# A change to a kernel

A Trainium2 kernel in raw Bass. Each change is traced through the code before it is run; then its result is given, and at the end why.

## The inputs

From the reference program:

~~~python
D_MODEL = 1024
BATCH = 1
SEQ = 256
DEPTH = 2
N_A_LAYERS = DEPTH // 2
N_B_LAYERS = DEPTH - N_A_LAYERS
LRU_WIDTH = D_MODEL * 3 // 2
LRU_BLOCKS = 16
LRU_BLOCK_W = LRU_WIDTH // LRU_BLOCKS
CONV_WIDTH = 4
LRU_C = 8.0
N_Q_HEADS = 16
N_KV_HEADS = 2
GROUP = N_Q_HEADS // N_KV_HEADS
HEAD_DIM = 64
ATT_WIDTH = N_Q_HEADS * HEAD_DIM
WINDOW = 128
BLOCK = 128
EPS = 1e-6
DEPTH_2 = 1
N_HEADS_MOBA = 8
N_HEADS_SB = 8
D_MOBA = N_HEADS_MOBA * HEAD_DIM
D_SB = N_HEADS_SB * HEAD_DIM
MOBA_BLOCK = 256
MOBA_TOP_K = 3
Q_CHUNK = 128
ROPE_THETA = 500000.0
ROPE_DIM = HEAD_DIM // 4
D_FF = 2816
FFN_RES = 0.5
D_IN = 3 * D_MOBA + 3 * D_SB + 2 * D_MODEL
NEG = -1e30
_drawn_inputs = setup_inputs
def setup_inputs(seed=0):
    out = dict(first_inputs(seed))
    for name, value in second_inputs(seed + 1).items():
        if name != "x":
            out[name + "_2"] = value
    return out
def setup_inputs(seed=0):
    import zlib
    import numpy as np
    out = dict(_drawn_inputs(seed))
    spreads = {}
    factors = {'a_norm_g': 5.197,
     'a_gate_r_b': 8.0,
     'a_gate_i_b': 8.0,
     'kv_norm_g': 8.0,
     'k_norm_g': 8.0,
     'b_norm_g': 8.0,
     'q_norm_g': 8.0,
     'sinks': 41.343,
     'ffn1_norm_2': 21.744,
     'mix_norm_2': 21.824,
     'b_gate_2': 200.0,
     'ffn2_norm_2': 23.864}
    for name, (base, spread) in spreads.items():
        noise = np.random.default_rng([zlib.crc32(name.encode()), seed]).standard_normal(out[name].shape)
        drawn = base * np.exp(spread * noise) if base else spread * noise
        out[name] = __import__('jax').numpy.asarray(drawn.astype(out[name].dtype))
    for name, factor in factors.items():
        out[name] = (out[name] * factor).astype(out[name].dtype)
    return out
~~~

## The kernel

This version passes the check below. Parts that the changes do not touch are left out, as marked.

~~~python
from contextlib import ExitStack
import numpy as np
import concourse.bass as bass
from concourse import mybir
F32 = mybir.dt.float32
F32R = mybir.dt.float32r
I32 = mybir.dt.int32
ACT = mybir.ActivationFunctionType
ALU = mybir.AluOpType
AX = mybir.AxisListType
P = 128
T = 256
TB = T // P
D = 1024
KD = D // P
LRU = 1536
LT = LRU // P
# ... lines 18 to 24 left out
DFF = 2816
FT = DFF // P
EPS = 1e-6
SCALE = HD ** -0.5
FFN_RES = 0.5
# ... lines 30 to 38 left out
HALF = 4 * T
RING = 4
# ... lines 41 to 44 left out
C_X, C_G, C_AO, C_KV, C_Q, C_BG, C_BO, C_F1, C_D1 = 0, 6, 12, 18, 19, 23, 27, 31, 53
C_MIX, C_BR, C_WO, C_F2, C_D2, C_END = 64, 84, 88, 92, 114, 125
H_RI = [8, 14, 16, 18]
def half_of(chunk):
    return 2 * chunk + 2 * sum(h <= 2 * chunk + 2 * g for g, h in enumerate(H_RI))
CONV_W, CONV_B, BR, BI, LAM = 0, 48, 60, 72, 84
# ... lines 51 to 62 left out
STICK_FILL = [1, 2, 2, 1, 1, 2, 1, 1, 2, 1, 0, 2, 0]
def fill(counts, first, r):
    return range(first + sum(counts[:r]), first + sum(counts[:r + 1]))
# ... lines 66 to 68 left out
    return 3 if n == 3 else 6 + n % 2
def score_bank(n):
    return (0, 1, 5, 7)[n % 4] if n < NQ else n % 2
POOL_SUMS = []
DVE_SUMS = [1, 2, 3, 4]
MERGED = [(0, 1), (1, 1), (2, 2), (4, 2), (6, 2)]
WARM = (8, 3)
TOKEN_BANKS = [(0, 0), (0, 1), (1, 0), (1, 1)]
def ffn_two(n, j, u):
    return ((3, 1), (2, 0))[j][u] if n == 0 and j < 2 else 2 - 2 * (j % 2) + u
def ffn_parts(n, j, u):
    return n * FT + 2 * j + u + 1
def gate_bank(c):
    return (4, 5, 7)[c % 3]
def mix_bank(c):
    return 7 if c == 6 else 4 + c % 2
def constants():
    c = np.zeros((P, N_CONST), np.float32)
    p = np.arange(P)[:, None]
    j = np.arange(P)[None, :]
    c[:, IDENT:IDENT + P] = p == j
    c[:, TRI:TRI + P] = p >= j
    k = np.arange(T)[None, :]
    dist = P + p - k
# ... lines 93 to 99 left out
def build(nc, I, out):
    ctx = ExitStack()
    with ctx:
        def sb(name, shape, dt=F32):
            return ctx.enter_context(nc.sbuf_tensor(name, shape, dt))
        def sem(name):
            return ctx.enter_context(nc.semaphore(name))
        stage = sb("stage", [P, 2, 2, HALF])
        w_hi = sb("w_hi", [P, RING, HALF], F32R)
        w_lo = sb("w_lo", [P, RING, HALF], F32R)
        gate_st = sb("gate_st", [P, 2, 2, GATE_COLS])
        xres = sb("xres", [P, KD, T])
        acts = sb("acts", [P, 30, 2, T], F32R)
        a_hi, a_lo = acts[:, :, 0, :], acts[:, :, 1, :]
        arena = sb("arena", [P, 62, T])
        rows_n = sb("rows_n", [KD, P])
        rows_a = sb("rows_a", [ROWS_A, P])
        rows_b = sb("rows_b", [ROWS_B, P])
        par_n = sb("par_n", [P, KD])
# ... lines 119 to 144 left out
        two = [ctx.enter_context(nc.psum_tensor(f"bank{2 * b}", [P, 2, 512], F32)) for b in range(4)]
        bank = [two[b // 2][:, b % 2, :] for b in range(8)]
# ... lines 147 to 149 left out
        SQ, XNF = 24, 32
# ... lines 151 to 154 left out
        x_in, con_in = [sem(f"x_in{tb}") for tb in range(TB)], sem("con_in")
        xs_a, xs_d, xt_done, w_first, w_first_hi, ms_part = (
            sem(n) for n in ("xs_a", "xs_d", "xt_done", "w_first", "w_first_hi", "ms_part"))
        rows_n_in, rows_a_in, rows_b_in = sem("rows_n_in"), sem("rows_a_in"), sem("rows_b_in")
        pos_in, sink_in, id_in = sem("pos_in"), sem("sink_in"), sem("id_in")
        stage_in = [sem(f"stage_in{q}") for q in range(4)]
        gate_in = [sem("gate_in0"), sem("gate_in1")]
        set_done = sem("set_done")
        hi_done, w_done, ring_free = sem("hi_done"), sem("w_done"), sem("ring_free")
        acc_done, x_ready, sq_ready, ms_ready = sem("acc_done"), sem("x_ready"), sem("sq_ready"), sem("ms_ready")
        std_ready, rstd_ready, rb_ready, rb_sb = sem("std_ready"), sem("rstd_ready"), sem("rb_ready"), sem("rb_sb")
        xn_ready, xh_ready, xl_ready = sem("xn_ready"), sem("xh_ready"), sem("xl_ready")
        xh_second = sem("xh_second")
        par_t, par_ready, lam_e, lam_step, lam_ready = (
            sem(n) for n in ("par_t", "par_ready", "lam_e", "lam_step", "lam_ready"))
        conv_b, conv_s, conv_x, xbh, xbl = sem("conv_b"), sem("conv_s"), sem("conv_x"), sem("xbh"), sem("xbl")
        ri_sig = sem("ri_sig")
        lru_a, lru_t, lru_aa, lru_m, lru_s, lru_bx, lru_b, lru_h, lru_silu = (
            sem(n) for n in ("lru_a", "lru_t", "lru_aa", "lru_m", "lru_s", "lru_bx", "lru_b", "lru_h", "lru_silu"))
        gate_raw, y_f, y_hi, y_lo = sem("gate_raw"), sem("y_f"), sem("y_hi"), sem("y_lo")
        qg_ready, sink_col = sem("qg_ready"), sem("sink_col")
        hn_inv = sem("hn_inv")
        v_raw, tok_raw = sem("v_raw"), sem("tok_raw")
        sq_add, sq_sum, sq_half = sem("sq_add"), sem("sq_sum"), sem("sq_half")
        q_raw, hn_sq, hn_sum, hn_std, hn_tok, hn_turn, hn_done = (
            sem(n) for n in ("q_raw", "hn_sq", "hn_sum", "hn_std", "hn_tok", "hn_turn", "hn_done"))
        bias_ready, s_done, s_max, s_neg, p_exp, den_inv, p_norm, p_last, t_done, t_out, o_done, o_out = (
            sem(n) for n in ("bias_ready", "s_done", "s_max", "s_neg", "p_exp", "den_inv", "p_norm", "p_last",
                             "t_done", "t_out", "o_done", "o_out"))
        ff_g, ff_u, m_val = sem("ff_g"), sem("ff_u"), sem("m_val")
        ff_low, ff_add = sem("ff_low"), sem("ff_add")
        silu_b, gate_up, yb_f, yb_hi, yb_lo = (sem(n) for n in ("silu_b", "gate_up", "yb_f", "yb_hi", "yb_lo"))
        ff_silu, ff_f, ff_hi, ff_lo = sem("ff_silu"), sem("ff_f"), sem("ff_hi"), sem("ff_lo")
        trig_s, trig_r, trig_abs, trig_ready = sem("trig_s"), sem("trig_r"), sem("trig_abs"), sem("trig_ready")
        m_raw, rope_a, rope_done = sem("m_raw"), sem("rope_a"), sem("rope_done")
        rope_turn, rope_out = sem("rope_turn"), sem("rope_out")
        z_done, z_sb, sb_abs, sb_exp, sb_ln, sp_done, c_done, d_done, w_exp = (
            sem(n) for n in ("z_done", "z_sb", "sb_abs", "sb_exp", "sb_ln", "sp_done", "c_done", "d_done", "w_exp"))
        sp_hi, sp_lo, tri_in = sem("sp_hi"), sem("sp_lo"), sem("tri_in")
        ym_hi, ym_lo, g_sig = sem("ym_hi"), sem("ym_lo"), sem("g_sig")
        br_done, mg_a, mg_b, mg_f, mg_hi, mg_lo = (
            sem(n) for n in ("br_done", "mg_a", "mg_b", "mg_f", "mg_hi", "mg_lo"))
        fin_acc, fin_sq, fin_g, fin_bias, fin_std, fin_inv = (
            sem(n) for n in ("fin_acc", "fin_sq", "fin_g", "fin_bias", "fin_std", "fin_inv"))
        fin_gain_in, fin_a, fin_d, out_done = sem("fin_gain_in"), sem("fin_a"), sem("fin_d"), sem("out_done")
        def source(n):
# ... lines 201 to 203 left out
            chunk = next(c for c in range(C_END) if half_of(c) == n - n % 2)
# ... lines 205 to 207 left out
        def wide(t3):
            return t3.rearrange("p t n -> p (t n)")
# ... lines 210 to 226 left out
        def stick_two(n):
            two_parts = acts[:, 16 + 2 * (n % 2):18 + 2 * (n % 2), :, :].rearrange("p k s t -> p (k s t)")
            return two_parts[:, 0:SC], two_parts[:, SC:2 * SC]
        tri, all_ones = acts[:, 24, 0, 0:P], acts[:, 24, 0, P:T]
# ... lines 231 to 238 left out
        def head_cols(n):
            return slice(8 * n, 8 * n + (4 if n == 0 else 8))
        k_twice = tiles(45, 2)
        ident = con[:, IDENT:IDENT + P]
        GAINS = [par_n[:, :]] + [par_b[:, g:g + KD] for g in (KV_G, B_G, F1_G, MIX_G, F2_G, FIN_G)]
        block = ctx.enter_context(nc.Block())
        @block.sync
        def _(sp):
# ... lines 247 to 249 left out
            def load(chunk, src, first=None):
                n = src.shape[1] // 2
                for h in range(2):
                    if first is not None:
                        sp.wait_ge(w_done, first + h)
# ... lines 255 to 262 left out
            def stream(chunk, n, view):
# ... lines 264 to 268 left out
                if turns > 1:
                    base = split(chunk + j - 2)
# ... lines 271 to 276 left out
            def pairs(chunk, wa, wb):
                base = split(chunk - 2)
# ... lines 279 to 281 left out
            def col_pairs(chunk, n, w):
                base = split(chunk - 2)
# ... lines 284 to 398 left out
        def _(pe):
            SPLIT = ((w_hi, a_hi), (w_hi, a_lo), (w_lo, a_hi))
            def passes(dst, slot, c, k, start, stop):
                for n, (w, a) in enumerate(SPLIT):
                    mm = pe.matmul(dst, w[:, slot, c:c + P],
                                   a[:, k, :] if isinstance(k, int) else a[:, bass.ds(k, 1), :],
                                   start=start and n == 0, stop=stop and n == 2, skip_group_check=True)
                return mm
            def by_token(dst, slot, c, n, k, tb, start, stop):
                for i, (w, a) in enumerate(SPLIT):
                    mm = pe.matmul(dst, a[:, k, tb * P:(tb + 1) * P], w[:, slot, c:c + n],
                                   start=start and i == 0, stop=stop and i == 2, skip_group_check=True)
                return mm
            def turn_ahead(k):
# ... lines 413 to 419 left out
                for tb in range(TB):
                    mm = pe.transpose(bank[5 + k % 3][:, tb * P:(tb + 1) * P], x_rst[:, tb, k * P:(k + 1) * P], ident)
                mm.then_inc(xt_done, 1)
            def col_half(chunk, h, b, first_tile=0, normed=None, ready=None, token=False):
# ... lines 424 to 426 left out
                else:
                    pe.wait_ge(w_done, half + 1 if ready is None else ready)
                for kk in range(4):
                    k = 4 * h + kk
                    if chunk == C_X:
                        if k == 2:
                            pe.wait_ge(w_done, 1)
                        if k < KD - 2:
                            turn_ahead(k + 2)
                    if normed is not None:
                        pe.wait_ge(xl_ready, KD * normed + k + 1)
                    if token:
                        for tb in range(TB):
                            mm = by_token(bank[b][:, tb * T:(tb + 1) * T], half % RING, kk * T, T,
                                          first_tile + k, tb, k == 0 and tb == 0, k == KD - 1)
                        continue
                    for m in range(2):
                        mm = passes(bank[b][:, m * T:(m + 1) * T], half % RING, kk * T + m * P,
                                    first_tile + k, k == 0 and m == 0, k == KD - 1)
                mm.then_inc(ring_free, 1)
            def wide_half(chunk, h, p, normed=None, ready=None):
                half = half_of(chunk) + h
                pe.wait_ge(w_done, half + 1 if ready is None else ready)
                for kk in range(4):
                    k = 4 * h + kk
                    if normed is not None:
                        pe.wait_ge(xl_ready, KD * normed + k + 1)
                    for m in range(2):
# ... lines 455 to 458 left out
                        mm = pe.matmul(two[p][:, m, 0:T], w_lo[:, half % RING, c:c + P], a_hi[:, k, :],
                                       start=False, stop=False, skip_group_check=True)
                        if k:
                            mm = pe.matmul(two[p][:, m, :], w_hi[:, half % RING, c:c + P], wide(acts[:, k, :, :]),
                                           start=False, stop=k == KD - 1, skip_group_check=True)
                mm.then_inc(ring_free, 1)
            def token_piece(chunk, j, banks, normed=None):
                half = half_of(chunk) + j
                pe.wait_ge(w_done, half + 1)
                for kk in range(2):
                    k = 2 * (j % 4) + kk
                    if normed is not None:
                        pe.wait_ge(xl_ready, KD * normed + k + 1)
                    for tb in range(TB):
                        mm = by_token(bank[banks[tb]][:, :], half % RING, kk * 2 * T, 2 * T, k, tb, k == 0, k == KD - 1)
                mm.then_inc(ring_free, 1)
# ... lines 475 to 477 left out
            def row_half(chunk, h, k, acc=(0, 1, 2, 3), first=False, last=None, ready=None, later=None):
                half = half_of(chunk) + h
                pe.wait_ge(w_done, half + 1 if ready is None else ready)
                for m in range(KD):
                    if later is not None and m == KD // 2:
                        pe.wait_ge(*later)
                    mm = passes(bank[acc[m // 2]][:, (m % 2) * T:(m % 2 + 1) * T], half % RING, m * P, k,
                                first and m % 2 == 0, last is not None)
                    if last is not None and m in (1, 3, 5):
                        mm.then_inc(last, 1)
                mm.then_inc(ring_free, 1)
            def token_bank(tb, h):
                return bank[2 * tb + h]
            def row_by_token(half, k, tb, h):
                slot, t, c = half % RING, slice(tb * P, (tb + 1) * P), slice(h * 512, (h + 1) * 512)
                for w, a in ((w_hi, a_lo), (w_lo, a_hi), (w_hi, a_hi)):
                    mm = pe.matmul(token_bank(tb, h)[:, :], a[:, k, t], w[:, slot, c], start=False, stop=w is w_hi and a is a_hi,
                                   skip_group_check=True)
                return mm
            def down_by_token(c_down, first):
                pe.wait_ge(x_ready, 20)
                for tb, h in TOKEN_BANKS:
                    for q in range(4):
                        pe.matmul(token_bank(tb, h)[:, q * P:(q + 1) * P], xres[:, 4 * h + q, tb * P:(tb + 1) * P], ident,
                                  is_transpose=True, start=q == 0, stop=False, skip_group_check=True)
                for c in range(10):
                    pe.wait_ge(ff_lo, first + c + 1)
                    for r in range(2):
                        half = half_of(c_down + c) + r
                        pe.wait_ge(w_done, half + 1)
                        for tb, h in TOKEN_BANKS:
                            mm = row_by_token(half, 8 + 2 * c + r, tb, h)
                        mm.then_inc(ring_free, 1)
                pe.wait_ge(ff_lo, first + 11)
                half = half_of(c_down + 10)
                pe.wait_ge(w_done, half + 2)
                for tb, h in TOKEN_BANKS:
                    row_by_token(half, 28, tb, h)
                    row_by_token(half + 1, 29, tb, h).then_inc(fin_acc, 1)
            def row_tail(chunk, k, acc=(0, 1, 2, 3), last=None):
                half = half_of(chunk)
                pe.wait_ge(w_done, half + 2)
                for b in range(4):
                    for h in range(2):
                        for m in (2 * b, 2 * b + 1):
                            mm = passes(bank[acc[b]][:, (m % 2) * T:(m % 2 + 1) * T], (half + h) % RING, m * P, k + h,
                                        False, h == 1)
                        if b == 3:
                            mm.then_inc(ring_free, 1)
                    if b < 3:
                        mm.then_inc(last, 1)
            def mean_squares(n, b):
                pe.wait_ge(sq_sum, n)
                for tb in range(TB):
                    mm = pe.matmul(bank[b][:, tb:tb + 1], tiles(SQ)[:, tb * P:(tb + 1) * P], ones[:, 0:1],
                                   start=True, stop=True)
                mm.then_inc(ms_ready, 1)
            def roots(n, b):
                pe.wait_ge(rstd_ready, n + 1)
                for tb in range(TB):
                    mm = pe.matmul(bank[b][:, tb * P:(tb + 1) * P], n_rstd[:, tb:tb + 1].to_broadcast([P, P]),
                                   ident, start=True, stop=True)
                mm.then_inc(rb_ready, 1)
# ... lines 541 to 547 left out
            pe.transpose(bank[7][:, 0:KD], rows_n[:, :], con[0:KD, IDENT:IDENT + KD]).then_inc(par_t, 1)
            for tb in range(TB):
                pe.wait_ge(x_in[tb], 16)
                for m in range(KD):
                    c = (m % 2) * T + tb * P
                    mm = pe.transpose(bank[m // 2][:, c:c + P], x_tok[:, tb, m * P:(m + 1) * P], ident)
                    if tb == 1 and m % 2:
                        mm.then_inc(acc_done, 1)
# ... lines 556 to 558 left out
            def gates(g):
                banks = ((0, 1, 2), (3, 6, 7))[g % 2]
                for w in range(2):
                    half = H_RI[g] + w
                    pe.wait_ge(w_done, half + 1)
# ... lines 564 to 570 left out
                    for k, m, c in GATE_TILES:
                        q = 3 * w + m
                        done[m] += 1
                        mm = passes(bank[banks[q // 2]][:, (q % 2) * T:(q % 2 + 1) * T], half % RING, c, 8 + 3 * g + k,
                                    done[m] == 1 and q % 2 == 0, done[m] == (2, 3, 2)[m])
                    mm.then_inc(ring_free, 1)
            for c in range(6):
# ... lines 578 to 586 left out
                if c == 3:
                    pe.wait_ge(x_ready, 4)
# ... lines 589 to 608 left out
            def head_turn(n):
# ... lines 610 to 613 left out
                for m in range(2):
                    for tb in range(TB):
                        mm = pe.transpose(bank[turn_bank(n)][:, m * T + tb * P:m * T + (tb + 1) * P],
                                          src[:, tb * T + m * P:tb * T + (m + 1) * P], ident)
                mm.then_inc(hn_turn, 1)
            def swa_half(j):
                s, h = divmod(j, 2)
                if h == 0 and s >= 3:
                    last = {3: 1, 4: 0}.get(s, s - 1)
                    if last < 5:
                        pe.wait_ge(tok_raw, last + 1)
                    else:
                        pe.wait_ge(q_raw, last - 4)
# ... lines 627 to 641 left out
            def scores_of_two(n, q, k, t):
# ... lines 643 to 648 left out
                for c, w, keys in ((0, P, P), (P, T, T)):
                    for i in range(2):
                        r = slice(i * HD, (i + 1) * HD)
                        mm = pe.matmul(bank[score_bank(n + i)][:, c:c + w], q[r, t * T + c:t * T + c + P], k[r, 0:keys],
                                       start=True, stop=True)
                        if c:
                            mm.then_inc(s_done, 1)
            def turn(n):
# ... lines 657 to 665 left out
                for c in range(3):
                    at = c * P + (c > 0)
                    mm = pe.transpose(bank[2 + n % 2][:, c * P:(c + 1) * P], p[:, at:at + P], ident)
                mm.then_inc(t_done, 1)
            def values_of_two(n, o, v, w):
                c = (n // 2 % 2) * T
                for i in range(2):
                    pe.matmul(bank[o][i * HD:(i + 1) * HD, c:c + T], v[i][0], w[i][:, 0:T], start=True, stop=False,
                              skip_group_check=True)
                for i in range(2):
                    pe.matmul(bank[o][i * HD:(i + 1) * HD, c + P:c + T], v[i][1], w[i][:, T:SC], start=False, stop=True,
                              skip_group_check=True).then_inc(o_done, 1)
# ... lines 678 to 687 left out
            for g in range(6):
# ... lines 689 to 696 left out
                if g >= 2:
                    first = 4 * g - 8
                    pe.wait_ge(t_out, first + 4)
# ... lines 700 to 703 left out
                    kv = first // 8 * HD
                    v = [vt[:, tb * P + kv:tb * P + kv + HD] for tb in range(TB)]
                    for n in (first, first + 2):
# ... lines 707 to 724 left out
            row_tail(C_BO + 3, 14, acc=(0, 1, 4, 5), last=acc_done)
            def ffn(n, c_pair, c_down, normed):
                first = n * (FT // 2)
                def pair(j, i=0, normed=None):
                    if j == 2:
                        pe.wait_ge(rb_sb, 2 * n + 2)
                    if j >= 2:
                        pe.wait_ge(ff_add, ffn_parts(n, *((1, 0) if j == 2 else (j - 2, 1))) + i * 4)
                    for u in range(2):
                        for h in range(2):
                            half = half_of(c_pair) + 4 * j + 2 * u + h
                            wide_half(c_pair + u, h, ffn_two(n, j, u), normed=normed if u == 0 else None,
                                      ready=half + 1 + i * 8)
                            if j == 1 and (u, h) == (0, 0):
                                pe.wait_ge(ff_add, ffn_parts(n, 0, 0))
                                mean_squares(2 * n + 2, 6 - 2 * n)
                            if j == 1 and (u, h) == (0, 1):
                                roots(2 * n + 2, 7 - 2 * n)
                pair(0, normed=normed)
                pair(1)
                pair(2)
                with pe.Fori(0, (FT // 2 - 3) // 2) as i:
                    pair(3, i)
                    pair(4, i)
                if n == 1:
                    down_by_token(c_down, first)
                    return
                for c in range(2):
                    pe.wait_ge(ff_lo, first + c + 1)
                    for h in range(2):
                        row_half(c_down + c, h, 8 + 2 * c + h, first=c == 0 and h == 0)
                base = half_of(c_down)
                with pe.Fori(0, 4) as i:
                    for c in range(2):
                        pe.wait_ge(ff_lo, i * 2 + (first + c + 3))
                        for h in range(2):
                            row_half(c_down + c, h, i * 4 + (12 + 2 * c + h), ready=i * 4 + (base + 5 + 2 * c + h))
                pe.wait_ge(ff_lo, first + 11)
                row_tail(c_down + 10, 8 + 20, last=acc_done)
            ffn(0, C_F1, C_D1, normed=3)
            VALUES = (4, 5, 10, 11)
            def mix_half(j):
                c, h = divmod(j, 2)
                if c < 6:
                    if j == 8:
                        pe.wait_ge(m_raw, 2)
                    token_piece(C_MIX, j, MIX_TWO[j // 4], normed=4 if j < 4 else None)
                    return
                if h == 0 and c == 6:
                    pe.wait_ge(m_raw, 4)
                if h == 0 and c == 7:
# ... lines 776 to 784 left out
            for j in range(12):
# ... lines 786 to 790 left out
                if j in MIX_TURN:
# ... lines 792 to 795 left out
                    for t in range(2):
                        for tb in range(TB):
                            mm = pe.transpose(bank[6][:, t * T + tb * P:t * T + (tb + 1) * P],
                                              mix_tok(n)[:, tb * T + t * P:tb * T + (t + 1) * P], ident)
                    mm.then_inc(rope_turn, 1)
            pe.wait_ge(rope_out, 4)
            v = tiles(16, 4)
            for r in range(NH + LAG + 2):
# ... lines 804 to 815 left out
                for j in fill(MOBA_FILL, 12, r):
# ... lines 817 to 820 left out
            for r in range(NH + 5):
                if r < NH and r % 2 == 0:
# ... lines 823 to 825 left out
                    for i in range(2):
                        s = slice(i * HD, (i + 1) * HD)
# ... lines 828 to 865 left out
            for c in range(2):
                for h in range(2):
                    row_half(C_BR + 2 + c, h, 12 + 2 * c + h, acc=(4, 5, 6, 7), first=c == 0 and h == 0,
                             last=br_done if c and h else None)
# ... lines 870 to 878 left out
        def _(act):
            def f(out_, in_, func, **kw):
                return nc.scalar.activation(out_, in_, func, **kw)
            def hi(n, i=0, step=0):
# ... lines 883 to 886 left out
                if n >= RING:
                    act.wait_ge(ring_free, n - RING + 1 + i * step)
                f(w_hi[:, n % RING, 0:src.shape[-1]], src, ACT.Copy).then_inc(hi_done, 1)
# ... lines 890 to 963 left out
            for n in range(half_of(C_G)):
# ... lines 965 to 973 left out
                if n in x_end:
# ... lines 975 to 977 left out
                    for m in range(2):
                        t = 2 * c + m
                        f(tiles(XB + t), bank[4 + c % 2][:, m * T:(m + 1) * T], ACT.Identity,
                          scale=par_a[:, CONV_W + 3 * LT + t:CONV_W + 3 * LT + t + 1],
# ... lines 982 to 1050 left out
            def tok_out(n):
# ... lines 1052 to 1055 left out
                for tb in range(TB):
                    y = f(by_tok(n)[:, tb * w:(tb + 1) * w], bank[swa_bank(n)][:, tb * T:tb * T + w], ACT.Identity,
                          scale=n_rstd[:, tb:tb + 1])
# ... lines 1059 to 1067 left out
            def head_out(n):
                act.wait_ge(hn_turn, n + 1)
                f(tiles(41, 2) if n == 0 else tiles(2 * n - 2, 2), bank[turn_bank(n)][:, :], ACT.Identity,
                  scale=par_b[:, K_G:K_G + 1] if n == 0 else q_gain[:, 0:1]).then_inc(hn_done, 1)
# ... lines 1072 to 1150 left out
            def ffn(n, c_pair, c_down):
                first, base = n * (FT // 2), half_of(c_pair) + 4
# ... lines 1153 to 1202 left out
            def mix_values(c):
                act.wait_ge(ring_free, half_of(C_MIX) + 2 * c + 2)
# ... lines 1205 to 1209 left out
                for tb in range(TB):
                    at = 20 * T + tb * 512 + (c % 2) * T
                    v = f(flat[:, at:at + T], bank[4 + c % 2][:, tb * T:(tb + 1) * T], ACT.Identity,
                          scale=n_rstd[:, tb:tb + 1])
                v.then_inc(m_val, 1)
            def branch_hi(b):
                act.wait_ge(o_done, NQ + 4 * b + 4)
                f(a_hi[:, 8 + 2 * b:10 + 2 * b, :], each(bank[6 + b % 2][:, :]), ACT.Copy).then_inc(ym_hi, 1)
            H_M = half_of(C_MIX)
            def mix_slot(j):
                if j == 3:
                    root(3)
                if j in MIX_TURN:
                    n = MIX_TURN[j]
                    act.wait_ge(rope_turn, n + 1)
                    f(tiles(2 * n, 2), bank[6][:, :], ACT.Copy, scale=SCALE if n < 2 else 1.0).then_inc(rope_out, 1)
                hi(H_M + 4 + j)
                if j in (11, 21, 23):
                    mix_values(j // 2)
# ... lines 1229 to 1243 left out
            for r in range(NH + 5):
                if r < NH:
# ... lines 1246 to 1250 left out
                    f(stick_ln(r), stick_ln(r), ACT.Exp, scale=-1.0).then_inc(sb_exp, 1)
# ... lines 1252 to 1261 left out
            for j in fill(STICK_FILL, 24, NH + 4):
                mix_slot(j)
            branch_hi(3)
            act.wait_ge(m_raw, 16)
            H_B = half_of(C_BR)
            for m in range(2 * KD):
# ... lines 1268 to 1272 left out
            for i, (t, n) in enumerate(MERGED):
                act.wait_ge(mg_f, i + 1)
                f(a_hi[:, 16 + t:16 + t + n, :], each(tiles(t, n)), ACT.Copy).then_inc(mg_hi, 1)
# ... lines 1276 to 1282 left out
            norm(4, half_of(C_F2), [(5, 0)])
# ... lines 1284 to 1288 left out
            def final_root(tb):
                act.wait_ge(fin_sq, 2 * tb + 2)
                act.wait_ge(fin_bias, tb + 1)
                f(n_std[:, tb:tb + 1], fin_ms[:, 2 * tb + 1:2 * tb + 2], ACT.Sqrt, scale=1.0 / D, bias=fin_ba[:, tb:tb + 1])\
                    .then_inc(fin_std, 1)
            def final_scaled(tb):
# ... lines 1295 to 1297 left out
                f(y, y, ACT.Identity, scale=n_rstd[:, tb:tb + 1]).then_inc(fin_a, 1)
# ... lines 1299 to 1307 left out
        def _(dve):
            def lo(n, i=0, step=0):
                if n >= half_of(C_END):
                    return
                src, landed, count = source(n)
                w = src.shape[-1]
                dve.wait_ge(hi_done, n + 1 + i * step)
                dve.tensor_tensor(w_lo[:, n % RING, 0:w], src, w_hi[:, n % RING, 0:w].bitcast(F32), ALU.subtract)\
                    .then_inc(w_done, 1)
            def low(dst, src, n):
                return dve.tensor_tensor(a_lo[:, dst:dst + n, :], each(src), a_hi[:, dst:dst + n, :].bitcast(F32), ALU.subtract)
            NEXT = [0, C_KV, C_F1, C_MIX, C_F2, C_END]
            def add(n, b, scale=1.0):
                if b == 3:
                    dve.wait_ge(ring_free, half_of(NEXT[n]))
                else:
                    dve.wait_ge(acc_done, 3 * n + b + 2)
                x, acc = wide(xres[:, 2 * b:2 * b + 2, :]), bank[(0, 1, 4, 5)[b] if n == 2 else b]
                dve.scalar_tensor_tensor(x, acc[:, :], scale, x, ALU.mult, ALU.add).then_inc(x_ready, 1)
            def residual(n, scale=1.0):
                for b in range(4):
                    add(n, b, scale)
            def root_inv(n):
                dve.wait_ge(std_ready, n + 1)
                dve.reciprocal(n_rstd[:, :], n_std[:, :]).then_inc(rstd_ready, 1)
            def gained_lo(s, dst, k):
                if s == 2:
                    dve.wait_ge(xh_second, k + 1)
                else:
                    dve.wait_ge(xh_ready, KD * (s - (s > 2)) + k + 1)
                dve.scalar_tensor_tensor(a_lo[:, dst + k, :], xres[:, k, :], GAINS[s][:, k:k + 1],
                                         a_hi[:, dst + k, :].bitcast(F32), ALU.mult, ALU.subtract).then_inc(xl_ready, 1)
            def norm(n, scale, half, sets):
                lo(half)
                lo(half + 1)
                for b in range(5):
                    if b < 4:
                        add(n, b, scale)
# ... lines 1346 to 1349 left out
                for k in range(KD):
                    if k == KD // 2:
# ... lines 1352 to 1354 left out
                if n in DVE_SUMS:
                    i = 2 * DVE_SUMS.index(n)
                    dve.wait_ge(sq_ready, 4 * n)
                    dve.tensor_tensor(tiles(SQ, 4), tiles(SQ, 4), tiles(SQ + 4, 4), ALU.add).then_inc(sq_half, 1)
                    dve.wait_ge(sq_half, i + 1)
                    dve.tensor_tensor(tiles(SQ, 2), tiles(SQ, 2), tiles(SQ + 2, 2), ALU.add).then_inc(sq_half, 1)
                    dve.wait_ge(sq_half, i + 2)
                    dve.tensor_tensor(tiles(SQ), tiles(SQ), tiles(SQ + 1), ALU.add).then_inc(sq_sum, 1)
# ... lines 1363 to 1366 left out
            def rooted(t, b, scale=1.0):
# ... lines 1368 to 1370 left out
                if scale == 1.0:
                    return dve.tensor_tensor(y, x, by, ALU.mult)
                return dve.scalar_tensor_tensor(y, x, scale, by, ALU.mult, ALU.mult)
            dve.wait_ge(par_t, 1)
            dve.tensor_copy(par_n[:, :], bank[7][:, 0:KD]).then_inc(par_ready, 1)
            dve.wait_ge(x_in[1], 16)
            dve.tensor_tensor_reduce(tiles(SQ + 6, 2), x_tok[:, 1, 2 * T:D], x_tok[:, 1, 2 * T:D], 1.0, 0.0, ALU.mult, ALU.add,
                                     accum_out=fin_ms[:, 1:2]).then_inc(ms_part, 1)
            dve.wait_ge(ms_part, 2)
            dve.tensor_tensor(n_ms[:, 1:2], fin_ms[:, 0:1], fin_ms[:, 1:2], ALU.add).then_inc(ms_ready, 1)
# ... lines 1381 to 1386 left out
            def normalised_lo(k):
                dve.wait_ge(xh_ready, k + 1)
                dve.scalar_tensor_tensor(a_lo[:, k, :], bank[5 + k % 3][:, 0:T], GAINS[0][:, k:k + 1],
                                         a_hi[:, k, :].bitcast(F32), ALU.mult, ALU.subtract).then_inc(xl_ready, 1)
# ... lines 1391 to 1401 left out
            dve.tensor_tensor(w_lo[:, 0, 2 * T:HALF], stage[:, 0, 0, 2 * T:HALF], w_hi[:, 0, 2 * T:HALF].bitcast(F32),
                              ALU.subtract).then_inc(w_done, 1)
# ... lines 1404 to 1419 left out
            def lam_ratio(n):
                if n == 9:
                    dve.wait_ge(lam_e, 2)
                    dve.tensor_scalar(den, e, 2.0, 1.0, ALU.add, ALU.mult).then_inc(lam_step, 1)
# ... lines 1424 to 1434 left out
            def lam_series(n):
                if 12 <= n < 18:
                    lam_after(n - 6)
                    dve.scalar_tensor_tensor(ser, ser, 1.0 / (37 - 2 * n), z2, ALU.add, ALU.mult).then_inc(lam_step, 1)
                if n == 18:
                    lam_after(12)
                    dve.scalar_tensor_tensor(ser, ser, 1.0, z, ALU.add, ALU.mult).then_inc(lam_step, 1)
                    lam_after(13)
                    dve.scalar_tensor_tensor(ser, ser, 2.0, big, ALU.mult, ALU.add).then_inc(lam_step, 1)
# ... lines 1444 to 1678 left out
            def angles():
# ... lines 1680 to 1692 left out
                for part in TURN_PARTS:
                    step(dve.scalar_tensor_tensor(r, turns, -part, r, ALU.mult, ALU.add))
                dve.tensor_scalar(r, r, -PI_LOW, PI_LOW, ALU.max, ALU.min).then_inc(trig_r, 1)
            def ffn(n, c_pair, c_down):
                first, base = n * (FT // 2), half_of(c_pair) + 4
                def pair(j, i=0):
                    gate, up, hid = (tiles(t + 2 * (j % 2), 2) for t in (40, 36, 44))
                    def both_parts(u, j=j):
                        dve.wait_ge(ff_low, ffn_parts(n, j, u) + i * 4)
                        y = tiles((40, 36)[u] + 2 * (j % 2), 2).rearrange("p (t n) -> p t n", t=2)
                        dve.tensor_tensor(y, y, two[ffn_two(n, j, u)][:, :, 0:T], ALU.add).then_inc(ff_add, 1)
                    def rooted_sum(u, scale=1.0):
                        dve.wait_ge(ff_add, ffn_parts(n, j, u) + i * 4)
                        y = (gate, up)[u].rearrange("p (t n) -> p t n", t=2)
                        by = spread[:, :].unsqueeze(1).to_broadcast([P, 2, T])
                        if scale == 1.0:
                            return dve.tensor_tensor(y, y, by, ALU.mult)
                        return dve.scalar_tensor_tensor(y, y, scale, by, ALU.mult, ALU.mult)
                    if j != 1:
                        lo(base + 4 * j, i, 8)
# ... lines 1713 to 1715 left out
                    lo(base + 4 * j + 1, i, 8)
                    if j == 0:
                        lo(base + 2)
                        both_parts(1)
                        lo(base + 3)
                        root_inv(2 * n + 2)
                        lo(base + 4)
                        roots_out(2 * n + 2, 7 - 2 * n)
                        rooted_sum(0).then_inc(ff_g, 1)
                    if j:
                        lo(base + 4 * j + 2, i, 8)
                        both_parts(1)
                    rooted_sum(1, FFN_RES if n == 1 else 1.0).then_inc(ff_u, 1)
                    if j == 0:
                        both_parts(0, 1)
                    dve.wait_ge(ff_silu, first + j + 1 + i * 2)
                    dve.wait_ge(ff_u, first + j + 1 + i * 2)
                    dve.tensor_tensor(hid, gate, up, ALU.mult).then_inc(ff_f, 1)
                    if j:
                        lo(base + 4 * j + 3, i, 8)
                    dve.wait_ge(ff_hi, first + j + 1 + i * 2)
                    if j < 3:
                        low(8 + 2 * j, hid, 2).then_inc(ff_lo, 1)
                    else:
                        at = bass.ds(i * 4 + (8 + 2 * j), 2)
                        dve.tensor_tensor(a_lo[:, at, :], each(hid), a_hi[:, at, :].bitcast(F32), ALU.subtract)\
                            .then_inc(ff_lo, 1)
                for j in range(3):
                    pair(j)
                with dve.Fori(0, (FT // 2 - 3) // 2) as i:
                    pair(3, i)
                    pair(4, i)
                if n == 0:
                    angles()
                base_d = half_of(c_down) + 4
                with dve.Fori(0, 4) as i:
                    for h in range(4):
                        lo(base_d + h, i, 4)
                lo(base_d + 16)
                lo(base_d + 17)
            ffn(0, C_F1, C_D1)
            norm(3, FFN_RES, half_of(C_MIX), [(4, 0)])
            def rope(n):
                def turned(t):
                    return t[:, 0:TB * 4 * 2 * ROT].rearrange("p (b h n) -> p b h n", b=TB, h=4)
                def per_head(t):
                    return t.unsqueeze(2).to_broadcast([P, TB, 4, t.shape[-1]])
                dve.wait_ge(m_raw, n + 1)
                x = mix_tok(n).rearrange("p (b h n) -> p b h n", b=TB, h=4)
                a, b = slice(0, ROT), slice(ROT, 2 * ROT)
                one, two = turned(tiles(52)), turned(tiles(54))
                dve.tensor_tensor(one, x[:, :, :, 0:2 * ROT], per_head(cosine[:, :, :]), ALU.mult).then_inc(rope_a, 1)
                dve.tensor_tensor(two[:, :, :, a], x[:, :, :, b], per_head(sine[:, :, a]), ALU.mult).then_inc(rope_a, 1)
                dve.tensor_tensor(two[:, :, :, b], x[:, :, :, a], per_head(sine[:, :, b]), ALU.mult).then_inc(rope_a, 1)
                dve.wait_ge(rope_a, 3 * n + 3)
                dve.tensor_tensor(x[:, :, :, 0:2 * ROT], one, two, ALU.add).then_inc(rope_done, 1)
# ... lines 1772 to 1774 left out
            H_M = half_of(C_MIX)
            def mix_out(c):
                dve.wait_ge(ring_free, H_M + (4 * (c // 2) + 4 if c < 4 else 2 * c + 2))
                if c >= 4:
                    rooted(2 * c - 4 if c < 10 else 2 * c + 8, mix_bank(c), SCALE if c in (6, 7) else 1.0).then_inc(m_raw, 1)
                    return
                if c >= 2:
                    dve.wait_ge(rope_turn, c - 1)
                for tb in range(TB):
                    y = dve.tensor_scalar(mix_tok(c)[:, tb * T:(tb + 1) * T], bank[MIX_TWO[c // 2][tb]][:, c % 2 * T:(c % 2 + 1) * T],
                                          n_rstd[:, tb:tb + 1], 1.0, ALU.mult, ALU.mult)
                y.then_inc(m_raw, 1)
            def mix_slot(j):
                c = j // 2
                if j == 3:
                    root_inv(3)
                if j == 4:
                    dve.wait_ge(rstd_ready, 4)
                    mix_out(0)
                    rope(0)
                    mix_out(1)
                if j == 5:
                    rope(1)
                    roots_out(3)
                if j == 8:
                    mix_out(2)
                    rope(2)
                    mix_out(3)
                if j == 9:
                    rope(3)
                if j % 2 and c >= 6 and c not in (10, 11):
                    mix_out(c)
                lo(H_M + 4 + j)
            dve.wait_ge(trig_ready, 2)
            for j in range(12):
                mix_slot(j)
            for r in range(NH + 5):
# ... lines 1812 to 1815 left out
                if r >= 1:
                    for j in fill(MOBA_FILL, 12, r - 1):
                        mix_slot(j)
# ... lines 1819 to 1821 left out
            dve.wait_ge(o_done, NQ + NH)
            for r in range(NH + 5):
                if r < NH:
                    dve.wait_ge(z_done, r + 1)
                    if r >= 6:
                        dve.wait_ge(o_done, NQ + NH + r - 5)
                    dve.tensor_tensor(stick_z(r), bank[r % 2][:, 0:SC], con[:, SBMASK:SBMASK + SC], ALU.add)\
                        .then_inc(z_sb, 1)
                if 3 <= r < NH + 3:
                    n = r - 3
                    dve.wait_ge(c_done, n + 1)
                    dve.tensor_tensor(stick_z(n), stick_z(n), bank[2 + n % 2][:, 0:SC], ALU.subtract).then_inc(d_done, 1)
                if r < NH:
                    n = r
                    dve.wait_ge(sb_ln, n + 1)
                    if n >= 2:
                        dve.wait_ge(c_done, n - 1)
                    sp_h, sp_l = stick_two(n)
                    dve.scalar_tensor_tensor(stick_sp(n), stick_z(n), 0.0, stick_ln(n), ALU.max, ALU.add)\
                        .then_inc(sp_done, 1)
                    dve.wait_ge(sp_done, n + 1)
                    dve.tensor_copy(sp_h, stick_sp(n)).then_inc(sp_hi, 1)
                    dve.wait_ge(sp_hi, n + 1)
                    dve.tensor_tensor(sp_l, stick_sp(n), sp_h.bitcast(F32), ALU.subtract).then_inc(sp_lo, 1)
                if r >= 1:
                    for j in fill(STICK_FILL, 24, r - 1):
                        mix_slot(j)
                if r == 9:
                    branch_lo(2)
            for j in fill(STICK_FILL, 24, NH + 4):
                mix_slot(j)
            branch_lo(3)
            H_B = half_of(C_BR)
            for h in range(4, 8):
                lo(H_B + h)
            for b in range(4):
                if b < 3:
                    dve.wait_ge(br_done, b + 1)
                else:
                    dve.wait_ge(ring_free, H_B + 4)
# ... lines 1862 to 1865 left out
            def other(i):
# ... lines 1867 to 1869 left out
                else:
                    dve.wait_ge(ring_free, H_B + 8)
                dve.wait_ge(g_sig, KD + t + n)
# ... lines 1873 to 1875 left out
            def merged(i):
# ... lines 1877 to 1879 left out
                dve.tensor_tensor(tiles(t, n), tiles(32 + t, n), tiles(40 + t, n), ALU.add).then_inc(mg_f, 1)
# ... lines 1881 to 1904 left out
            norm(4, 1.0, half_of(C_F2), [(5, 0)])
# ... lines 1906 to 1946 left out
~~~

## The check

Each version is built for the chip and then run in the instruction-level simulator with its race detector on. The run must end, and the outputs must be finite and agree with the reference within bounds. A version can fail by a data race, a semaphore race, a deadlock, NaN or inf, wrong values, a read of memory that it has not written, or a refusal by the build. The simulator fills memory that was never written with NaN and refuses most reads of bytes that still belong to an earlier tile.

## Change 1, to the kernel above

~~~diff
--- before.py
+++ after.py
@@ -78,6 +78,9 @@
     return ((3, 1), (2, 0))[j][u] if n == 0 and j < 2 else 2 - 2 * (j % 2) + u
 def ffn_parts(n, j, u):
     return n * FT + 2 * j + u + 1
+def down_bank(m):
+    return (m + 4) % 8
+WIDE_ROWS = 18
 def gate_bank(c):
     return (4, 5, 7)[c % 3]
 def mix_bank(c):
@@ -182,7 +185,7 @@
             sem(n) for n in ("bias_ready", "s_done", "s_max", "s_neg", "p_exp", "den_inv", "p_norm", "p_last",
                              "t_done", "t_out", "o_done", "o_out"))
         ff_g, ff_u, m_val = sem("ff_g"), sem("ff_u"), sem("m_val")
-        ff_low, ff_add = sem("ff_low"), sem("ff_add")
+        ff_low, ff_add, down_low = sem("ff_low"), sem("ff_add"), sem("down_low")
         silu_b, gate_up, yb_f, yb_hi, yb_lo = (sem(n) for n in ("silu_b", "gate_up", "yb_f", "yb_hi", "yb_lo"))
         ff_silu, ff_f, ff_hi, ff_lo = sem("ff_silu"), sem("ff_f"), sem("ff_hi"), sem("ff_lo")
         trig_s, trig_r, trig_abs, trig_ready = sem("trig_s"), sem("trig_r"), sem("trig_abs"), sem("trig_ready")
@@ -526,6 +529,12 @@
                             mm.then_inc(ring_free, 1)
                     if b < 3:
                         mm.then_inc(last, 1)
+            def wide_row(half, k, m, start):
+                w, b = slice(m * P, (m + 1) * P), bank[down_bank(m)]
+                both = wide(acts[:, k, :, :]) if isinstance(k, int) else acts[:, bass.ds(k, 1), :, :]
+                high = a_hi[:, k, :] if isinstance(k, int) else a_hi[:, bass.ds(k, 1), :]
+                pe.matmul(b[:, :], w_hi[:, half % RING, w], both, start=start, stop=False, skip_group_check=True)
+                return pe.matmul(b[:, 0:T], w_lo[:, half % RING, w], high, start=False, stop=False, skip_group_check=True)
             def mean_squares(n, b):
                 pe.wait_ge(sq_sum, n)
                 for tb in range(TB):
@@ -749,18 +758,49 @@
                 if n == 1:
                     down_by_token(c_down, first)
                     return
-                for c in range(2):
-                    pe.wait_ge(ff_lo, first + c + 1)
+                base = half_of(c_down)
+                pe.wait_ge(ff_lo, 1)
+                pe.wait_ge(w_done, base + 2)
+                for part in ((4, 5, 6, 7), (0, 1, 2, 3)):
+                    if part[0] == 0:
+                        pe.wait_ge(ff_add, FT)
                     for h in range(2):
-                        row_half(c_down + c, h, 8 + 2 * c + h, first=c == 0 and h == 0)
-                base = half_of(c_down)
-                with pe.Fori(0, 4) as i:
+                        for m in part:
+                            mm = wide_row(base + h, 8 + h, m, h == 0)
+                        if part[0] == 0:
+                            mm.then_inc(ring_free, 1)
+                def wide_rows(c, k, ready):
+                    pe.wait_ge(w_done, ready)
+                    for m in range(KD):
+                        mm = wide_row(c, k, m, False)
+                    mm.then_inc(ring_free, 1)
+                pe.wait_ge(ff_lo, 2)
+                for h in range(2):
+                    wide_rows(base + 2 + h, 10 + h, base + 3 + h)
+                with pe.Fori(0, 3) as i:
                     for c in range(2):
-                        pe.wait_ge(ff_lo, i * 2 + (first + c + 3))
+                        pe.wait_ge(ff_lo, i * 2 + (c + 3))
                         for h in range(2):
-                            row_half(c_down + c, h, i * 4 + (12 + 2 * c + h), ready=i * 4 + (base + 5 + 2 * c + h))
-                pe.wait_ge(ff_lo, first + 11)
-                row_tail(c_down + 10, 8 + 20, last=acc_done)
+                            wide_rows(base + 2 * c + h, i * 4 + (12 + 2 * c + h), i * 4 + (base + 5 + 2 * c + h))
+                pe.wait_ge(ff_lo, 9)
+                for h in range(2):
+                    wide_rows(base + 16 + h, 24 + h, base + 17 + h)
+                pe.wait_ge(ff_lo, 10)
+                for h in range(2):
+                    pe.wait_ge(w_done, base + 19 + h)
+                    for m in range(KD):
+                        mm = passes(bank[down_bank(m)][:, 0:T], (base + 18 + h) % RING, m * P, 26 + h, False, False)
+                    mm.then_inc(ring_free, 1)
+                pe.wait_ge(ff_lo, 11)
+                pe.wait_ge(w_done, base + 22)
+                for b in range(4):
+                    for h in range(2):
+                        for m in (2 * b, 2 * b + 1):
+                            mm = passes(bank[down_bank(m)][:, 0:T], (base + 20 + h) % RING, m * P, 28 + h, False, h == 1)
+                        if b == 3:
+                            mm.then_inc(ring_free, 1)
+                    if b < 3:
+                        mm.then_inc(acc_done, 1)
             ffn(0, C_F1, C_D1, normed=3)
             VALUES = (4, 5, 10, 11)
             def mix_half(j):
@@ -1322,8 +1362,17 @@
                     dve.wait_ge(ring_free, half_of(NEXT[n]))
                 else:
                     dve.wait_ge(acc_done, 3 * n + b + 2)
+                if n == 3:
+                    x = xres[:, 2 * b:2 * b + 2, :]
+                    if b == 0:
+                        dve.wait_ge(down_low, 4)
+                    dve.scalar_tensor_tensor(x, two[(b + 2) % 4][:, :, 0:T], scale, x, ALU.mult, ALU.add).then_inc(x_ready, 1)
+                    return
                 x, acc = wide(xres[:, 2 * b:2 * b + 2, :]), bank[(0, 1, 4, 5)[b] if n == 2 else b]
                 dve.scalar_tensor_tensor(x, acc[:, :], scale, x, ALU.mult, ALU.add).then_inc(x_ready, 1)
+            def add_low(b):
+                x = xres[:, 2 * b:2 * b + 2, :]
+                dve.scalar_tensor_tensor(x, two[(b + 2) % 4][:, :, T:2 * T], FFN_RES, x, ALU.mult, ALU.add).then_inc(down_low, 1)
             def residual(n, scale=1.0):
                 for b in range(4):
                     add(n, b, scale)
@@ -1754,6 +1803,9 @@
                 lo(base_d + 16)
                 lo(base_d + 17)
             ffn(0, C_F1, C_D1)
+            dve.wait_ge(ring_free, half_of(C_D1) + WIDE_ROWS)
+            for b in range(4):
+                add_low(b)
             norm(3, FFN_RES, half_of(C_MIX), [(4, 0)])
             def rope(n):
                 def turned(t):
~~~

### Trace

1. Hunks in order.
- `down_bank(m) = (m + 4) % 8` and `WIDE_ROWS = 18` are new.
- `down_low` is a new semaphore.
- `wide_row` issues a 512-column matmul of `w_hi` by both activation parts into a whole bank, then `w_lo` by `a_hi` into columns 0:T.
- FFN 0's down projection moves from banks 0..3 (two row tiles per bank) to all eight banks (one per row tile). Halves 0..17 are wide and 18..21 use `passes` on 0:T.
- `add` for n == 3 reads `two[(b + 2) % 4][:, :, 0:T]` after `down_low` 4. `add_low` reads columns T:2T of those banks.
- The vector stream waits for `ring_free` at base+18, where base = half_of(C_D1), and calls `add_low` four times before `norm(3)`.

2. Bank map. m=0,1 use banks 4,5 = two[2]; m=2,3 use two[3]; m=4,5 use two[0]; m=6,7 use two[1]. `add(3, b)` and `add_low(b)` both use `two[(b + 2) % 4]`, giving 2,3,0,1 for b=0..3. The tiles match xres slices 2b, 2b+1.

3. Arithmetic. `wide(acts[:, k, :, :])` is a_hi then a_lo. Columns 0:T hold w_hi·a_hi + w_lo·a_hi, and T:2T hold w_hi·a_lo. Their sum equals the three products of `SPLIT`. The last halves put all three in 0:T. Both parts are scaled by FFN_RES, so the total is the same.

4. Start flags. The first write to each bank is 512 columns wide with start=True at h=0. The zero region is the bank, and each m has its own bank, so no other group's bits are cleared. The following `w_lo` write finds the bits set and adds. Every column is written before it is read.

5. Are banks 0..3 free for the first part? Pair 9 used two[0], two[1]. The tensor stream waits for `w_done` base+2, produced by `lo(base+1)` in vector pair 10. Before that, vector pair 9 ran `rooted_sum(1)`, which waits for `ff_add` 20. Both drains of pair 9 are therefore complete. Banks 4..7 belong to pair 10 and are guarded by `pe.wait_ge(ff_add, FT)`: `ffn_parts(0,10,1)` = 22 = FT.

6. Does that wait of 22 deadlock? On the vector side it sits after `lo(base+2)`, whose high part needs `ring_free` base-1. Pair 10's own halves end at base-1 and are released before the down part. The printed lines need no release from the down phase. The scalar engine's pair body is left out.

7. Loop counts. Prologue halves 0,1 (k 8,9) and 2,3 (k 10,11). Loop i=0: halves 4..7, k 12..15, `w_done` base+5..8, `ff_lo` 3,4. i=1: k 16..19, `ff_lo` 5,6. i=2: halves 12..15, k 20..23, `w_done` up to base+16, `ff_lo` 8. Then 16,17 with k 24,25; 18,19 with k 26,27; 20,21 with k 28,29. Slots advance by 4 per trip, so the fixed `base + 2c + h` slot is right. `ring_free` receives 2+2+12+2+2+2 = 22, as before, and `acc_done` receives 3.

8. Operands. In the loop `both` is [P,1,2,T] against an output [P,512]. `passes` already gives [P,1,T] against [P,T]. Element counts agree at 512, one bank. `add_low` has one PSUM tensor input, one SBUF input and an SBUF output, which is legal for VectorE.

9. xres order. `add_low` increments `down_low` four times, and `add(3,0)` waits for 4, so the same-engine read after write is covered by a semaphore. Later adds follow that wait on the same queue.

10. What holds the tensor engine off while `add_low` reads? Before `add_low`, the vector queue passes `lo(base_d + 17)` = lo(base+21), so `w_done` reaches base+22. Then it waits for `ring_free` ≥ base+18, meaning halves 0..17 are finished. At that point the tensor engine has only `ff_lo` 10, `w_done` base+19, `w_done` base+20, `ff_lo` 11 and `w_done` base+22 to pass. All are signalled by vector instructions earlier than `add_low(0)`. None depends on `down_low`; the tensor stream never waits for it.

11. Concretely, half 18 runs `passes(bank[down_bank(m)][:, 0:T], ...)` over banks 4,5,6,7,0,1,2,3, as do halves 19, 20 and 21. Meanwhile `add_low(0)` reads `two[2][:, :, T:2T]`, banks 4 and 5, on all partitions; `add_low(1)` reads 6 and 7, and so on. The columns differ, but bank and quadrants are the same.

12. Does the disjointness of columns close this? The Trainium skill's PSUM page states that TensorE write and VectorE read in the same bank × quadrant at once raise `PSUM_COLLISION`, also at disjoint columns, and that guarding must be by bank rather than address. Four halves of 24 matmuls each give a long window over every bank, and `lo(base+21)` becomes ready at about the moment half 17 is released. Overlap is close to certain.

13. Contrast with the final adds: `acc_done` for b comes after its two banks are complete, while later writes go to other banks. `add(3,3)` waits for all 22 releases. Those reads are ordered by bank, and only `add_low` is not.

14. Next use of the banks. Mean squares of norm 3 need all sums, so they follow the adds. The values of `MIX_TWO` and some norm lines are left out; no claim rests on them.

15. Weighing. Values, counts and progress check out. The one fault is that `add_low` reads banks which the tensor engine is writing, with no semaphore either way. The remaining doubt is whether the detector judges by bank or by bytes, since the bytes are disjoint. The forecast is a PSUM bank conflict reported as a data race.

Verdict before the run: it fails with a data race (chance of passing: 37 in 100).

### Result

The version failed with a data race.

~~~text
PsumBankConflict: PSUM bank conflict (core 0): DVE READ(bank4) and the earlier PE WRITE(bank4) both use PSUM bank 4, partitions 0-31, and nothing orders them: the earlier instruction is PE instruction #2861 and engine DVE is only synchronized with PE instructions through #2834.
Prior Instruction I-3571 :  PE Matmult out=[dt.float32@bank4_set:[[1024, 128], [1, 256]]] in=[dt.float32r@acts_set+13824:[[15360, 128], [1, 256]], dt.float32r@w_lo_set+1024:[[4096, 128], [1, 128]]] start_tensor_calc=False stop_tensor_calc=False tile_size=(128, 128) tile_position=(0, 0) 
Current Instruction I-8191 : DVE TensorScalarPtr wait:S[ring_free]>=132 out=[dt.float32@xres_set:[[2048, 128], [1, 512]]] in=[dt.float32@bank4_set+256:[[1024, 128], [512, 2], [1, 256]], 0.5, dt.float32@xres_set:[[2048, 128], [1, 512]]] op0=AluOpType.mult reverse0=False op1=AluOpType.add reverse1=False apply_transpose=False is_tensor_scalar_addr=False is_scalar_tensor_tensor=True is_tensor_tensor_scan=False negate_second_output=False  update:S[down_low]++1
~~~

## Trying a fix

Steps 10 to 12 found this. PE #2861 is 27 matmuls past #2834: half 18's 24, then the third of half 19 (k 27, slot 1) into bank 4. `ring_free` 132 releases `add_low(0)`; the tensor stream must wait on `down_low` before rewriting each pair.

~~~diff
--- before.py
+++ after.py
@@ -790,4 +790,6 @@
                     pe.wait_ge(w_done, base + 19 + h)
                     for m in range(KD):
+                        if h == 0 and m % 2 == 0:
+                            pe.wait_ge(down_low, m // 2 + 1)
                         mm = passes(bank[down_bank(m)][:, 0:T], (base + 18 + h) % RING, m * P, 26 + h, False, False)
                     mm.then_inc(ring_free, 1)
~~~

Half 18 enters banks 4 and 5 only after `add_low(0)`, and each later pair likewise; halves 19 to 21 follow in queue order. No cycle shows: `add_low` needs `ring_free` at base+18 and `lo(base + 21)`, whose slot half 17 frees. Release counts stay 22. The remaining risk is a later reader of the eight banks in the left-out `MIX_TWO` and norm lines; banks 4 and 5 are added first, so that seems small. Chance of passing: 87 in 100.

The patched version passed the check.

The pass confirms that the four waits on `down_low` order every early read before half 18 rewrites its pair of banks, without a deadlock. The patch cures the fault (not run on a chip). It gives up half 18's free start on each pair and keeps the rest of the change. The forecast's doubt over `MIX_TWO` and the norm lines rested on left-out code; no conflict was reported there.

## Why change 1 failed

The rule is the one on the Trainium skill's PSUM page: two engines are kept apart by bank and quadrant, not by column. Before the change, each add of the down projection waited for `acc_done` or the full `ring_free`, so its accumulators had received their last write.

A chip would likely be harmed (not run): the same page reports mostly wrong reads even at disjoint columns when accesses overlap, and 96 matmuls follow half 17.

The trace in hindsight. Steps 10 to 12 decided it, and they hold. The counts in steps 5 and 7 hold on recount: 22 `ring_free` increments, `ffn_parts(0,10,1)` = 22, the `w_done` values and tiles 12 to 29. The result settles the doubt in step 15: for two engines in PSUM the detector judges by bank and quadrant, not by bytes. "Overlap is close to certain" in step 12 is an estimate of timing that no run shows; `lo(base+21)` also needs the scalar copy that itself waits for half 17. That the patched version passed bears out step 10's account of progress: a tensor-side wait on `down_low` before half 18 closes no cycle.

To carry over. When a drain reads some columns of a PSUM accumulator early, check that a wait orders that read against every other engine's access to any column of that bank in the same 32-partition quadrants. A count that proves the read columns final does not order the later writes.
